# A change to a kernel

A Trainium2 kernel in Tile. Each change is traced through the code before it is run; then its result is given, and at the end why.

## The inputs

From the reference program:

~~~python
D_MODEL = 1024
BATCH = 1
SEQ = 2048
DEPTH = 1
N_META = 16
BLOCK = 128
PAD = BLOCK - N_META
HEAD_DIM = 64
SB_HEADS = 8
SB_WIDTH = SB_HEADS * HEAD_DIM
SWA_Q_HEADS = 16
SWA_KV_HEADS = 2
SWA_GROUP = SWA_Q_HEADS // SWA_KV_HEADS
SWA_WIDTH = SWA_Q_HEADS * HEAD_DIM
SWA_KV_WIDTH = SWA_KV_HEADS * HEAD_DIM
WINDOW = 128
ROPE_THETA = 10000.0
RMS_EPS = 1e-6
SPLITS = (SB_WIDTH, SB_WIDTH, SB_WIDTH, SWA_WIDTH, SWA_KV_WIDTH, SWA_KV_WIDTH, SB_WIDTH, SWA_WIDTH, D_MODEL, D_MODEL)
IN_COLS = sum(SPLITS)
kernel_name = "hybrid_stickbreak_swa_sink_gated"
_drawn_inputs = setup_inputs
def setup_inputs(seed: int = 0) -> dict:
    key = jax.random.key(seed)
    ks = jax.random.split(key, 10)
    f32 = jnp.float32
    x = jax.random.normal(ks[0], (BATCH, SEQ, D_MODEL), f32)
    meta_tokens = jax.random.normal(ks[1], (N_META, D_MODEL), f32)
    norm_gain = 1.0 + 0.02 * jax.random.normal(ks[2], (DEPTH, D_MODEL), f32)
    w_in = jax.random.normal(ks[3], (DEPTH, D_MODEL, IN_COLS), f32) * D_MODEL ** -0.5
    w_branch_sb = jax.random.normal(ks[4], (DEPTH, SB_WIDTH, D_MODEL), f32) * SB_WIDTH ** -0.5
    w_branch_swa = jax.random.normal(ks[5], (DEPTH, SWA_WIDTH, D_MODEL), f32) * SWA_WIDTH ** -0.5
    w_out = jax.random.normal(ks[6], (DEPTH, D_MODEL, D_MODEL), f32) * D_MODEL ** -0.5
    attn_sinks = jax.random.normal(ks[7], (DEPTH, SWA_Q_HEADS), f32)
    final_norm_gain = 1.0 + 0.02 * jax.random.normal(ks[8], (D_MODEL,), f32)
    return {"x": x, "meta_tokens": meta_tokens, "norm_gain": norm_gain, "w_in": w_in,
            "w_branch_sb": w_branch_sb, "w_branch_swa": w_branch_swa, "w_out": w_out,
            "attn_sinks": attn_sinks, "final_norm_gain": final_norm_gain}
def setup_inputs(seed=0):
    import zlib
    import numpy as np
    out = dict(_drawn_inputs(seed))
    spreads = {}
    factors = {'meta_tokens': 4.942, 'norm_gain': 8.0, 'attn_sinks': 8.0, 'final_norm_gain': 3.0}
    for name, (base, spread) in spreads.items():
        noise = np.random.default_rng([zlib.crc32(name.encode()), seed]).standard_normal(out[name].shape)
        drawn = base * np.exp(spread * noise) if base else spread * noise
        out[name] = __import__('jax').numpy.asarray(drawn.astype(out[name].dtype))
    for name, factor in factors.items():
        out[name] = (out[name] * factor).astype(out[name].dtype)
    return out
~~~

## The kernel

This version passes the check below. Parts that the changes do not touch are left out, as marked.

~~~python
from contextlib import ExitStack
import concourse.bass as bass
import concourse.tile as tile
from concourse import mybir
from concourse._compat import with_exitstack
F32 = mybir.dt.float32
F32R = mybir.dt.float32r
I32 = mybir.dt.int32
AF = mybir.ActivationFunctionType
ALU = mybir.AluOpType
AX = mybir.AxisListType
PSUM = bass.MemoryType.PSUM
DRAM = bass.MemoryType.DRAM
P = 128
D = 1024
KT = D // P
SEQ = 2048
NM = 16
GT = 512
RW = GT + NM
NB = SEQ // P
EPS = 1e-6
LT = 5
XS = 4
QB = 4
MID = 3
XP = (3, 7)
HS = True
SR = 1.05
ULAG = 3
AB = 6
QW = 6.0
C_SBQ, C_SBK, C_SBV, C_SWQ, C_SWK, C_SWV, C_SBZ, C_SWZ, C_GSB, C_GSW = (
    0, 512, 1024, 1536, 2560, 2688, 2816, 3328, 4352, 5376)
def f32(ap):
    return ap.bitcast(F32)
@with_exitstack
def tile_kernel(ctx, tc, x, xt, meta, metat, gain, w_in, w_sb, w_sw, w_out, sinks, fgain,
                cost, sint, ident_c, sel_c, out):
    nc = tc.nc
    V, A, G, T = nc.vector, nc.scalar, nc.gpsimd, nc.tensor
    def DMA(dst, src):
        nc.sync.dma_start(*(t.bitcast(F32) if t.dtype == F32R else t for t in (dst, src)))
    ctx.enter_context(tc.manual_schedule(engines={mybir.EngineType.PE}))
    cp = ctx.enter_context(tc.tile_pool(name="const", bufs=1, side="left"))
    dp = ctx.enter_context(tc.tile_pool(name="dram", bufs=1, space=DRAM))
    pp = ctx.enter_context(tc.tile_pool(name="ps", bufs=1, space=PSUM))
    def ps(tag):
        return pp.tile([P, 512], F32, tag=tag, name="ps_" + tag, bufs={"g": 2, "z": 2, "zm": 1, "t": 2, "o": 1}[tag])
    A.preload_act_table_set("natural_log_exp_and_others")
    ident = cp.tile([P, P], F32, name="ident")
    DMA(ident, ident_c)
    gn = cp.tile([P, KT], F32, name="gn")
    DMA(gn, gain.rearrange("o (k p) -> p (o k)", p=P))
    sel = cp.tile([P, 2, P], I32, name="sel")
    skb = cp.tile([P, 16], F32, name="skb")
    def late_consts():
        for i in range(2):
            DMA(sel[:, i, :], sel_c)
        DMA(skb, sinks.to_broadcast([P, 16]))
    vm = cp.tile([P, 4, 2, P], F32R, name="vm")
    wm = [cp.tile([P, GT], F32R, name=f"wm{i}") for i in range(2)]
    vn = cp.tile([P, 4], F32, name="vn")
    vf = cp.tile([P, 16], F32, name="vf")
    mx = cp.tile([P, KT, 48], F32R, name="mx")
    for t in (vm, mx):
        V.memset(f32(t), 0.0)
    def dram(name, shape, dt=F32):
        return dp.tile(shape, dt, tag=name, name=name)
    qd = [[dram(f"qd{p}_{g}", [2, P, GT], F32R) for g in range(4)] for p in range(4)]
    kd = [[dram(f"kd{p}_{g}", [2, P, GT + (NM if g == 3 else 0)], F32R) for g in range(4)] for p in range(4)]
    vd = [[dram(f"vd{p}_{g}", [2, P, 4, P], F32R) for g in range(4)] for p in range(4)]
    zs = [[dram(f"zs{p}_{g}", [P, GT]) for g in range(4)] for p in range(4)]
    zw = [[dram(f"zw{p}_{g}", [P, GT]) for g in range(4)] for p in range(8)]
    gs = [[dram(f"gs{p}_{g}", [P, GT]) for g in range(4)] for p in range(8)]
    gw = [[dram(f"gw{p}_{g}", [P, GT]) for g in range(4)] for p in range(8)]
    od = [[dram(f"od{p}_{g}", [P, GT]) for g in range(4)] for p in range(4)]
    ow = [[dram(f"ow{p}_{g}", [P, GT]) for g in range(4)] for p in range(8)]
    ksv = dram("ksv", [P, 4, P], F32R)
    vsv = dram("vsv", [P, 2 * P], F32R)
    vsplit, hsplit = [False], [True]
    def split(h, l, src):
        if hsplit[0]:
            A.copy(h, src)
        else:
            G.tensor_scalar(h, src, 1.0, 1.0, op0=ALU.mult, op1=ALU.mult)
        (V if vsplit[0] else G).tensor_tensor(l, src, f32(h), op=ALU.subtract)
    def evac_split(h, l, acc, scale=1.0):
        A.activation(h, acc, AF.Copy, scale=scale)
        V.scalar_tensor_tensor(l, acc, scale, f32(h), op0=ALU.mult, op1=ALU.subtract)
    def rsqrt(r, ssq, pool):
        V.tensor_scalar(ssq, ssq, 1.0 / D, EPS, op0=ALU.mult, op1=ALU.add)
        A.activation(r, ssq, AF.Ln)
        A.activation(r, r, AF.Exp, scale=-0.5)
        t = pool.tile([P, 4], F32, tag="nwt", name="nwt", bufs=2)[:r.shape[0], :r.shape[1]]
        V.tensor_tensor(t, r, r, op=ALU.mult)
        V.tensor_tensor(t, t, ssq, op=ALU.mult)
        V.tensor_scalar(t, t, -0.5, 1.5, op0=ALU.mult, op1=ALU.add)
        V.tensor_tensor(r, r, t, op=ALU.mult)
    clock = [0.0]
    def weave(main, side, ratio, credit=0.0):
        for c in main:
            clock[0] += c
            credit = min(credit + c * ratio, 6.0)
            while credit > 0:
                n = next(side, None)
                if n is None:
                    credit = float("-inf")
                    break
                if n == 0:
# ... lines 111 to 114 left out
    def chain(*gens):
        for g in gens:
            yield from g
    def drain(*gens):
        for _ in chain(*gens):
            pass
    wp = ctx.enter_context(tc.tile_pool(name="w", bufs=1, side="right"))
    kept = {}
    put_off, ready = [], {}
    def load(c0, w=w_in):
        raw = wp.tile([P, KT, P], F32, tag="raw", name="raw", bufs=2)[:, :w.shape[2], :]
        DMA(raw, w[c0 // P])
        return raw
    def weights(c0, w=w_in, raw=None):
        if c0 in ready:
            return ready.pop(c0)
        n = w.shape[2]
        wh, wl = (wp.tile([P, KT, P], F32R, tag=t, name=t, bufs=3)[:, :n, :] for t in ("wh", "wl"))
        key = w.name, c0
        if key in kept:
            for t, k in zip((wh, wl), kept.pop(key)):
                DMA(t, k)
            return wh, wl
        raw = load(c0, w) if raw is None else raw
        split(wh, wl, raw)
        kept[key] = [dram(f"{t}_{w.name}_{c0}", [P, n, P], F32R) for t in "hl"]
        for t, k in zip((wh, wl), kept[key]):
            if put_off is None:
                DMA(k, t)
            else:
                put_off.append((k, t))
        return wh, wl
    cst = ExitStack()
    def rings():
        lp = cst.enter_context(tc.tile_pool(name="cl", bufs=1, side="left"))
        return lambda dt=F32R: lp.tile([P, GT], dt, tag="L", name="ringl", bufs=32)
    def gated(src, zz, k, g, ring, stg):
        a, b = stg(), stg()
        DMA(a, src[k][g])
        DMA(b, zz[k][g])
        V.tensor_tensor(a, a, b, op=ALU.mult)
        h, l = ring(), ring()
        A.copy(h, a)
        V.tensor_tensor(l, a, f32(h), op=ALU.subtract)
        return h, l
    def finish(ringl, osw, first):
        cp = cst.enter_context(tc.tile_pool(name="wb", bufs=1, side="right"))
        banks = iter(range(1 << 30))
        def bank():
            return ps("gzt"[next(banks) % 3])
        def ringr(dt=F32R):
            return cp.tile([P, GT], dt, tag="R", name="ringr", bufs=32)
        def small(tag, bufs):
            return cp.tile([P, GT], F32, tag=tag, name=tag, bufs=bufs)
        fg = cp.tile([P, D], F32, name="fg")
        DMA(fg, fgain.to_broadcast([P, D]))
        def project(acc, ws, ox):
            nk = len(ox)
            for k in range(nk):
                (wh, wl), (h, l) = ws, ox[k]
                T.matmul(acc, lhsT=wh[:, k, :], rhs=h, start=k == 0, stop=False)
                T.matmul(acc, lhsT=wh[:, k, :], rhs=l, start=False, stop=False)
                T.matmul(acc, lhsT=wl[:, k, :], rhs=h, start=False, stop=k == nk - 1)
        for half, groups in enumerate(halves):
            part, merged, wo = {}, {}, {}
            def out_weights(k, ch):
                raw = small("a", AB)
                DMA(raw, w_out[0, k * P:(k + 1) * P, ch * GT:(ch + 1) * GT])
                h, l = wo[k, ch] = ringr(), ringr()
                A.copy(h, raw)
                V.tensor_tensor(l, raw, f32(h), op=ALU.subtract)
# ... lines 186 to 213 left out
            for g in groups:
                for t0 in range(0, 4, 2):
                    res, ssq = {}, {}
                    end = (half, g, t0) == (1, groups[1], 2)
                    for ch in range(2):
                        cs = slice(ch * GT, (ch + 1) * GT)
                        for t in (t0, t0 + 1):
                            row = g * GT + t * P
                            if ch == 0:
                                res[t] = cp.tile([P, D], F32, tag="xr", name="res", bufs=3)
# ... lines 224 to 233 left out
                            sq = cp.tile([P, GT], mybir.dt.bfloat16, tag="a", name="sq", bufs=AB)
                            if ch == 0:
                                ssq[t] = cp.tile([P, 2], F32, tag="ssq", name="ssq2", bufs=4)
                            A.activation(sq, r, AF.Square, accum_out=ssq[t][:, ch:ch + 1])
                            if end and t == 3:
                                V.tensor_tensor(r, r, fg[:, cs], op=ALU.mult)
                                if ch == 0:
                                    s0 = cp.tile([P, 1], F32, tag="rs", name="rs2", bufs=4)
                                    V.tensor_scalar(s0, ssq[t][:, 0:1], 1.0 / D, EPS, op0=ALU.mult, op1=ALU.add)
                        if (g, t0, ch) == (groups[0], 0, 0):
                            for k in range(KT):
                                out_weights(k, 1)
                    for t in (t0, t0 + 1):
                        row = g * GT + t * P
                        if end and t == 3:
                            s1 = ssq[t][:, 1:2]
                            rs, u = (cp.tile([P, 1], F32, tag="rs", name="rs2", bufs=4) for _ in range(2))
                            A.activation(rs, s1, AF.Ln, bias=s0, scale=1.0 / D)
                            A.activation(rs, rs, AF.Exp, scale=-0.5)
                            V.tensor_scalar(u, s1, 1.0 / D, s0, op0=ALU.mult, op1=ALU.add)
                            V.scalar_tensor_tensor(u, rs, rs, u, op0=ALU.mult, op1=ALU.mult)
                            V.tensor_scalar(u, u, -0.5, 1.5, op0=ALU.mult, op1=ALU.add)
                            a, b = (res[t][:, ch * GT:(ch + 1) * GT] for ch in range(2))
                            A.activation(a, a, AF.Copy, scale=rs)
                            V.tensor_scalar(b, b, rs, u, op0=ALU.mult, op1=ALU.mult)
                            DMA(out[row:row + P, GT:], b)
                            A.activation(a, a, AF.Copy, scale=u)
                            DMA(out[row:row + P, :GT], a)
                            continue
                        V.tensor_tensor(ssq[t][:, 0:1], ssq[t][:, 0:1], ssq[t][:, 1:2], op=ALU.add)
                        rs = cp.tile([P, 1], F32, tag="rs", name="rs2", bufs=4)
                        rsqrt(rs, ssq[t][:, 0:1], cp)
                        for ch in range(2):
                            cs = slice(ch * GT, (ch + 1) * GT)
                            V.scalar_tensor_tensor(res[t][:, cs], res[t][:, cs], rs, fg[:, cs], op0=ALU.mult, op1=ALU.mult)
                        DMA(out[row:row + P, :], res[t])
                if half == 0:
                    g2 = halves[1][g - groups[0]]
                    osw2.update({(k, g2): gated(ow, zw, k, g2, ringl, lambda: small("a", AB)) for k in range(8)})
            osw = osw2
    fst = ExitStack()
    xp = fst.enter_context(tc.tile_pool(name="x", bufs=1, side="right"))
    tp = fst.enter_context(tc.tile_pool(name="tmp", bufs=1, side="right"))
    xh, xl = {}, {}
    def tmp(dt=F32, rows=P):
        return tp.tile([rows, GT], dt, tag="tmp", name="tmp", bufs=7)
    def ring_x(dt=F32):
        return tp.tile([P, GT], dt, tag="xs", name="xs", bufs=XS)
    def sums():
        return tp.tile([P, 2, 4], F32, tag="ssq", name="ssq", bufs=3)
    def squares(src, rows, n):
        ssq = sums()
        for i in range(n):
            for f in range(2):
                t = ring_x()
                DMA(t[:rows], src[i * rows:(i + 1) * rows, f * GT:(f + 1) * GT])
                A.activation(t[:rows], t[:rows], AF.Square, accum_out=ssq[:rows, f, i:i + 1])
        return ssq
    def scales(ssq, rows, n, tag="rs"):
        V.tensor_tensor(ssq[:rows, 0, :n], ssq[:rows, 0, :n], ssq[:rows, 1, :n], op=ALU.add)
        rs = tp.tile([P, 4], F32, tag=tag, name="rs", bufs=2)
        rsqrt(rs[:rows, :n], ssq[:rows, 0, :n], tp)
        return rs
    def spread(rs, rows, n):
        acc = ps("t")
        for i in range(n):
            T.transpose(acc[:, i * rows:(i + 1) * rows], rs[:rows, i:i + 1].to_broadcast([rows, P]), ident[:rows, :rows])
        return acc[:, :n * rows]
    def group_scales(g, tag="rs"):
        return scales(squares(x[g * GT:(g + 1) * GT, :], P, 4), P, 4, tag)
    def scale_rows(rs, rb=None):
        if rb is None:
            rb = tp.tile([P, GT], F32, tag="rb", name="rb", bufs=1)
        A.copy(rb, spread(rs, P, 4))
        return rb
    def x_tiles(key, n):
        xh[key] = xp.tile([P, KT, GT], F32R, tag=f"xh{n}", name="xh")
        xl[key] = xp.tile([P, KT, GT], F32R, tag=f"xl{n}", name="xl")
    def normal(g, k, t, rb):
        V.scalar_tensor_tensor(t, t, gn[:, k:k + 1], rb, op0=ALU.mult, op1=ALU.mult)
        A.copy(xh[g][:, k, :], t)
        yield
        V.tensor_tensor(xl[g][:, k, :], t, f32(xh[g][:, k, :]), op=ALU.subtract)
    def prep(g, rs):
        x_tiles(g, g % 2)
        rb = scale_rows(rs)
        for k in range(KT):
            t = ring_x()
            DMA(t, xt[g, k])
            drain(normal(g, k, t, rb))
    def prep_meta(rs):
        t = ring_x()[:, :KT * NM].rearrange("p (k t) -> p k t", k=KT)
        DMA(t, metat.rearrange("(k p) t -> p k t", p=P))
        rows = spread(rs, NM, 1)
        V.tensor_tensor(t, t, gn.unsqueeze(2).to_broadcast([P, KT, NM]), op=ALU.mult)
        V.tensor_tensor(t, t, rows.unsqueeze(1).to_broadcast([P, KT, NM]), op=ALU.mult)
        yield
        A.copy(mx[:, :, 0:NM], t)
        V.tensor_tensor(mx[:, :, 32:], t, f32(mx[:, :, 0:NM]), op=ALU.subtract)
    def gemm(acc, w, g, pm=None):
        wh, wl = w
        for k in range(KT):
            T.matmul(acc, lhsT=wh[:, k, :], rhs=xh[g][:, k, :], start=k == 0, stop=False)
            T.matmul(acc, lhsT=wh[:, k, :], rhs=xl[g][:, k, :], start=False, stop=False)
            T.matmul(acc, lhsT=wl[:, k, :], rhs=xh[g][:, k, :], start=False, stop=k == KT - 1)
            if k < KT - 1 or pm is not None:
                yield 0.65
        if pm is not None:
            gemm_meta(pm, w)
    def gemm_meta(pm, w):
        for k in range(KT):
            for t in w:
                T.matmul(pm[:48, :P], lhsT=mx[:, k, :], rhs=t[:, k, :], start=k == 0 and t is w[0],
                         stop=k == KT - 1 and t is w[1])
    def meta_sum(pm):
        t = tp.tile([NM, P], F32, tag="ms", name="ms", bufs=2)
        A.copy(t, pm[32:48, :P])
        V.tensor_tensor(t, pm[0:NM, :P], t, op=ALU.add)
        return t
    def meta_cols(ms, bank="zm"):
        tr = ps(bank)
        T.transpose(tr[:, :NM], ms, ident[:NM, :NM])
        return tr[:, :NM]
    def col_tile(w, g, use, first=False, bank="g"):
        acc = ps(bank)
        pm = ps("zm") if first else None
        yield from gemm(acc, w, g, pm)
        use(g, acc, None if pm is None else meta_sum(pm))
        yield 0.65
    def sb_k(p):
        def use(g, acc, ms):
            h, l = tmp(F32R), tmp(F32R)
            evac_split(h, l, acc)
            for i, t in enumerate((h, l)):
                DMA(kd[p][g][i][:, :GT], t)
            if ms is not None:
                def later():
                    mc = meta_cols(ms, "t" if p < 2 else "zm")
                    h, l = tmp(F32R)[:, :NM], tmp(F32R)[:, :NM]
                    A.copy(h, mc)
                    V.tensor_tensor(l, mc, f32(h), op=ALU.subtract)
                    for i, t in enumerate((h, l)):
                        DMA(kd[p][3][i][:, GT:], t)
                pending.append(later)
        return weights(C_SBK + p * P), use, True
    def sb_q(p):
        def use(g, acc, ms):
            h, l = tmp(F32R), tmp(F32R)
            evac_split(h, l, acc, 0.125)
            DMA(qd[p][g][0], h)
            DMA(qd[p][g][1], l)
        return weights(C_SBQ + p * P), use, False
    def to_rows(acc, hv, lv):
        t = tmp()
        A.copy(t, acc)
        def later():
            tr = ps("zm")
            for i in range(4):
                T.transpose(tr[:, i * P:(i + 1) * P], t[:, i * P:(i + 1) * P], ident)
            evac_split(hv, lv, tr.rearrange("p (b a d) -> p b a d", b=4, a=2))
        return later
    def meta_rows(ms, hv, lv):
        mv = ms.rearrange("p (a d) -> p a d", a=2)
        A.copy(hv, mv)
        V.tensor_tensor(lv, mv, f32(hv), op=ALU.subtract)
    pending, soon, late = [], [], []
    def flush(queue):
        todo = queue[:]
        del queue[:]
        for f in todo:
            f()
    def flush_all():
        while soon or late or pending:
            for queue in (soon, late, pending):
                flush(queue)
    def sb_v(p):
        def use(g, acc, ms):
            t, d = tmp(), tmp()
            A.copy(t, acc)
            V.tensor_tensor(d[:, :GT - 1], t[:, 1:], acc[:, :GT - 1], op=ALU.subtract)
            f0 = p % 2 * 8
            A.copy(vf[:, f0 + g % 2 * 4:f0 + g % 2 * 4 + 4], t.rearrange("p (b q) -> p b q", b=4)[:, :, 0])
            def join(nxt):
                V.tensor_tensor(d[:, GT - 1:], nxt, t[:, GT - 1:], op=ALU.subtract)
                if g % 2 == 0:
                    A.copy(vn[:, p:p + 1], t[:, 0:1])
            def rows():
                tr = ps("zm")
                for i in range(4):
                    T.transpose(tr[:, i * P:(i + 1) * P], d[:, i * P:(i + 1) * P], ident)
                vt = tp.tile([P, 4, 2, P], F32R, tag="vt", name="vt", bufs=1)
                evac_split(vt[:, :, :, 0:64], vt[:, :, :, 64:128], tr.rearrange("p (b a d) -> p b a d", b=4, a=2))
                DMA(vd[p][g].rearrange("a p b d -> p b a d"), vt)
            def firsts():
                tr = ps("zm")
                T.transpose(tr[:8, :P], vf[:, f0:f0 + 8], ident)
                vb = tmp(F32R)[:8, :2 * P].rearrange("p (a d) -> p a d", a=2)
                meta_rows(tr[:8, :P], vb[:, :, 0:64], vb[:, :, 64:128])
                DMA(vm[64 + 4 * g:72 + 4 * g, p], vb)
            def meta():
                mc = meta_cols(ms)
                m = tmp()
                mv, md = m[:, :NM + 1], m[:, 32:32 + NM]
                G.memset(mv[:, NM:], 0.0)
                A.copy(mv[:, :NM], mc)
                V.tensor_tensor(md, mv[:, 1:], mv[:, :NM], op=ALU.subtract)
                join(mv[:, 0:1])
                def turned():
                    tr = ps("t")
                    T.transpose(tr[:NM, :P], md, ident)
                    meta_rows(tr[:NM, :P], vm[0:NM, p, :, 0:64], vm[0:NM, p, :, 64:128])
                    A.copy(vm[32:32 + NM, p], f32(vm[0:NM, p]))
                    rows()
                soon.append(turned)
            if ms is None:
                join(vn[:, p:p + 1] if g % 2 else vf[:, f0 + 4:f0 + 5])
            pending.append(rows if ms is None else meta)
            if g % 2 == 0:
                pending.append(lambda: late.append(firsts))
        return weights(C_SBV + p * P), use, "back"
    def gate(c0, dst, silu):
        def use(g, acc, ms):
            e = tmp()
            A.activation(e, acc, AF.Sigmoid)
            if silu:
                V.tensor_tensor(e, acc, e, op=ALU.mult)
            DMA(dst[g], e)
        return weights(c0), use, False
    def tiles_by_tile(makes, groups, meta=False):
        for mk in makes:
            w, use, wants = mk()
            for n, g in enumerate(reversed(groups) if wants == "back" else groups):
                yield from lagged(col_tile(w, g, use, meta and wants and n == 0))
    def by_group(ts, groups, meta=False, bank="g"):
        for g in groups:
            for w, use, wants in ts:
                yield from lagged(col_tile(w, g, use, meta, bank))
    def lagged(gen):
        for n, c in enumerate(gen):
            yield c
            if n in (2, 4, 6):
                flush({2: soon, 4: late, 6: pending}[n])
    def window(half, groups, sp):
        kk = sp.tile([P, 4, 9 * P], F32R, name="kk")
        vv = sp.tile([P, 9, 2, P], F32R, name="vv")
        ct = sp.tile([P, 2 * GT], F32, name="ct")
        sn = sp.tile([P, 2 * GT], F32, name="sn")
        DMA(ct, cost[:, groups[0] * GT:(groups[0] + 2) * GT])
        DMA(sn, sint[:, groups[0] * GT:(groups[0] + 2) * GT])
        if half == 0:
            cm = sp.tile([P, NM], F32, name="cm")
            sm = sp.tile([P, NM], F32, name="sm")
            DMA(cm, cost[:, SEQ:])
            DMA(sm, sint[:, SEQ:])
            V.memset(f32(kk[:, :, 8 * P:]), 0.0)
            V.memset(f32(vv[:, 8]), 0.0)
        else:
            DMA(kk[:, :, 8 * P:], ksv)
            DMA(vv[:, 8].rearrange("p a d -> p (a d)"), vsv)
        def rope(acc, c, s, t, u, scale):
            for o in range(0, P, 64):
                A.activation(u[o:o + 32], acc[o + 32:o + 64], AF.Copy, scale=scale)
                A.activation(u[o + 32:o + 64], acc[o:o + 32], AF.Copy, scale=scale)
            V.scalar_tensor_tensor(t, acc, scale, c, op0=ALU.mult, op1=ALU.mult)
            V.tensor_tensor(u, u, s, op=ALU.mult)
            G.tensor_tensor(t, t, u, op=ALU.add)
        def put_k(t, c0, n):
            cs = slice(c0, c0 + n)
            for a in range(2):
                r = slice(64 * a, 64 * a + 64)
                o = slice(64 - 64 * a, 128 - 64 * a)
                for d in (r, o):
                    A.copy(kk[d, 2 * a, cs], t[r])
                for d in (r, o):
                    V.tensor_tensor(kk[d, 2 * a + 1, cs], t[r], f32(kk[r, 2 * a, cs]), op=ALU.subtract)
        def cols(n):
            return slice(n * GT, (n + 1) * GT)
        def sw_k():
            def use(g, acc, ms):
                n = g - groups[0]
                t = tmp()
                rope(acc, ct[:, cols(n)], sn[:, cols(n)], t, tmp(), 1.0)
                put_k(t, n * GT, GT)
                if ms is not None:
                    def later():
                        t, u = (tmp()[:, :NM] for _ in range(2))
                        rope(meta_cols(ms), cm, sm, t, u, 1.0)
                        put_k(t, 8 * P, NM)
                    pending.append(later)
            return weights(C_SWK), use, True
        def sw_v():
            def use(g, acc, ms):
                n = g - groups[0]
                rows = to_rows(acc, vv[:, 4 * n:4 * n + 4, :, 0:64], vv[:, 4 * n:4 * n + 4, :, 64:128])
                def later():
                    rows()
                    if ms is not None:
                        meta_rows(ms, vv[:NM, 8, :, 0:64], vv[:NM, 8, :, 64:128])
                    if half == 0 and n == 0:
                        DMA(ksv, kk[:, :, 0:P])
                        DMA(vsv, vv[:, 0].rearrange("p a d -> p (a d)"))
                pending.append(later)
            return weights(C_SWV), use, True
        qs = {}
        def sw_q(p):
            def use(g, acc, ms):
                n = g - groups[0]
                t = tmp()
                rope(acc, ct[:, cols(n)], sn[:, cols(n)], t, tmp(), 0.125)
                q = sp.tile([P, 2, GT], F32R, tag="q", name="q", bufs=QB)
                for a in range(2):
                    r = slice(64 * a, 64 * a + 64)
                    o = slice(64 - 64 * a, 128 - 64 * a)
                    A.copy(q[r, a, :], t[r])
                    V.tensor_tensor(q[o, a, :], t[r], f32(q[r, a, :]), op=ALU.subtract)
                qs[p, g] = q, clock[0] + QW
            return weights(C_SWQ + p * P), use, False
        def scores(s, g, i, st):
            kv = s // 2
            blk = 4 * (g - groups[0]) + i
            sc = sp.tile([P, 4, P + 1], F32, tag="sc", name="sc", bufs=4)
# ... lines 555 to 569 left out
            nm, den = (sp.tile([P, 4], F32, tag=t, name=t, bufs=2) for t in ("nm", "den"))
# ... lines 571 to 577 left out
        def differences(b):
            w = tmp().rearrange("p (b a d) -> p b a d", b=2, a=2)
            V.tensor_tensor(w, f32(vv[:, b:b + 2]), f32(vv[:, b + 1:b + 3]), op=ALU.subtract)
            t = tmp()[:, :2 * P].rearrange("p (b a d) -> p b a d", b=2, a=2)
            V.tensor_tensor(t, w[:, :, :, 0:64], w[:, :, :, 64:], op=ALU.add)
            d = ring_x(F32R).rearrange("p (b a d) -> p b a d", b=2, a=2)
            A.copy(d[:, :, :, 0:64], t)
            V.tensor_tensor(d[:, :, :, 64:], t, f32(d[:, :, :, 0:64]), op=ALU.subtract)
            dv.extend([d[:, 0], d[:, 1]])
        def turn(s, g, i, st):
            tr = ps("t")
            for hh in range(4):
                T.transpose(tr[:, hh * P:(hh + 1) * P], st["sc"][:, hh, :P], ident)
            ph, pl, ch, cl = (sp.tile([P, 4, P], F32R, tag=t, name=t, bufs=1) for t in ("ph", "pl", "ch", "cl"))
            evac_split(ph, pl, tr.rearrange("p (a k) -> p a k", a=4))
            for full, cur in ((ph, ch), (pl, cl)):
                G.affine_select(out=cur, in_=f32(full), pattern=[[0, 4], [-1, P]],
                                compare_op=ALU.is_ge, fill=0.0, base=0, channel_multiplier=1)
            st["p"] = (ph, pl, ch, cl)
        def values(s, g, i, st):
            kv = s // 2
            blk = 4 * (g - groups[0]) + i
            if i == 0:
                os_[0] = sp.tile([P, 2, GT], F32, tag="os", name="os", bufs=1)
# ... lines 602 to 618 left out
        def attend():
            units = [(s, g, i, {}) for s in range(4) for g in groups for i in range(4)]
            n = len(units)
            for u in range(n + ULAG):
                if u >= ULAG:
                    turn(*units[u - ULAG])
                yield 1.25
                if u < n:
                    last = 2 * units[u][0] + 1, units[u][1]
                    while last not in qs or (clock[0] < qs[last][1] and not ending):
                        yield 0
                    scores(*units[u])
                    if u < 4:
                        differences(2 * u)
                    yield 0.9
                if u >= ULAG:
                    values(*units[u - ULAG])
        return sw_k, sw_v, sw_q, attend, ending
    def stick(groups, bp):
# ... lines 638 to 645 left out
        def load_kv(h, g):
            p, a = divmod(h, 2)
            r = slice(64 * a, 64 * a + 64)
            if h not in kt:
                kt[h] = bp.tile([P, (4 - groups[0]) * GT + NM], F32R, tag="k", name="kt", bufs=2)
            for c in range(g, 4):
# ... lines 652 to 657 left out
                v = vc[h, c] = bp.tile([P, 4, P], F32R, tag="v", name="vc", bufs=5)
                DMA(v, vd[p][c][a])
        def load_q(h, g):
            p, a = divmod(h, 2)
            r = slice(64 * a, 64 * a + 64)
            q1 = bp.tile([P, GT], F32R, tag="q1", name="q1", bufs=2)
            q2 = bp.tile([P, GT], F32R, tag="q2", name="q2", bufs=2)
            for t in range(2):
                DMA(q1[64 * t:64 * t + 64], qd[p][g][t][r])
                DMA(q2[64 * t:64 * t + 64], qd[p][g][1 - t][r])
            return q1, q2
        state = {}
        def row(h, g, n, j):
# ... lines 671 to 682 left out
            zm = ps("zm") if own else None
# ... lines 684 to 688 left out
            r = bp.tile([P, RW], F32, tag="row", name="row", bufs=12)
# ... lines 690 to 699 left out
        def turn(h, g, n, i):
            i = 3 - i if n == 0 else i
            nr = i + 1 if n == 0 else 4
            tr = ps("t")
            for j in range(nr):
                k0 = (i - j) % 4 * P
                T.transpose(tr[:, j * P:(j + 1) * P], rows_of[h, g, n - (j > i), j][:, k0:k0 + P], ident)
            m = nr * P
            wh = bp.tile([P, GT], F32R, tag="wh", name="wth", bufs=3)
            wl = bp.tile([P, GT], F32R, tag="wl", name="wtl", bufs=3)
            evac_split(wh[:, :m], wl[:, :m], tr[:, :m])
            av_todo.append((h, g, vc[h, g + n][:, i, :], wh[:, :m], wl[:, :m], n == 0 and i == 3, i == (0 if g == 3 else 3) and g + n == 3))
        def turn_meta(h, g):
            p, a = divmod(h, 2)
            tr = ps("zm")
            for j in range(4):
                T.transpose(tr[:NM, j * P:(j + 1) * P], rows_of[h, g, 3 - g, j][:, GT - P * j:GT - P * j + NM], ident)
            w = wm[g % 2]
            evac_split(w[0:NM], w[32:32 + NM], tr[:NM])
            av_todo.append((h, g, vm[:, p, a, :], w, None, False, False))
        def values():
# ... lines 721 to 726 left out
            for r in (wh, wl):
                if r is not None:
                    T.matmul(o[:, :n], lhsT=v, rhs=r, start=first and r is wh, stop=last and r is wl)
            if last:
                p, a = divmod(h, 2)
                t = tmp(rows=64)
                A.copy(t, o[64:128])
                V.tensor_tensor(t, o[0:64], t, op=ALU.add)
                DMA(od[p][g][64 * a:64 * a + 64], t)
            return 0.22 if wl is None else 0.43
        steps = [(h, g, n, j) for h in range(8) for g in reversed(groups) for n in range(4 - g) for j in range(4)]
        n = len(steps)
        turned = []
        for s in range(n + LT + 3):
            if s < n:
                row(*steps[s])
                yield 0.45
            t = s - LT
            if 0 <= t < n:
                if sum(steps[t][1:3]) == steps[t][3] == 3:
                    turn_meta(*steps[t][:2])
                    turned.append(s)
                    yield 0.43
                turn(*steps[t])
                turned.append(s)
                yield 0.43
            while av_todo and turned[0] < s - 1:
                del turned[0]
                yield values()
    sbt = [lambda p=p, f=f: f(p) for f, p in ((sb_k, 0), (sb_k, 1), (sb_q, 0), (sb_v, 0), (sb_v, 1), (sb_q, 1),
                                              (sb_k, 2), (sb_v, 2), (sb_q, 2), (sb_k, 3), (sb_v, 3), (sb_q, 3))]
    gts = ([lambda p=p: gate(C_SBZ + p * P, zs[p], True) for p in range(4)]
           + [lambda p=p: gate(C_SWZ + p * P, zw[p], True) for p in range(8)]
           + [lambda p=p: gate(C_GSB + p * P, gs[p], False) for p in range(8)]
           + [lambda p=p: gate(C_GSW + p * P, gw[p], False) for p in range(8)])
    halves = ([2, 3], [0, 1])
    g0, g1 = halves[0]
    with (tc.tile_pool(name="start", bufs=1, side="left") as bp,
          tc.manual_schedule(engines={mybir.EngineType.DVE, mybir.EngineType.Activation, mybir.EngineType.SP})):
        hsplit[0] = vsplit[0] = True
        raws, accs, ms = [], {}, [None] * 3
        def unscaled(g, k, t):
            DMA(t, xt[g, k])
            uh, ul = xh["u", g][:, k, :], xl["u", g][:, k, :]
            A.activation(uh, t, AF.Copy, scale=gn[:, k:k + 1])
            V.scalar_tensor_tensor(ul, t, gn[:, k:k + 1], f32(uh), op0=ALU.mult, op1=ALU.subtract)
        def wide(g, i):
            t = bp.tile([P, D], F32, tag="row0", name="row0", bufs=3)
            DMA(t, x[g * GT + i * P:g * GT + (i + 1) * P, :])
            return t
        def square(t, ssq, i, f=0):
            A.activation(t, t, AF.Square, accum_out=ssq[:, f, i:i + 1])
        def products(g, n, tag):
            accs[g, n] = ps(tag)
            drain(gemm(accs[g, n], ts[n][0], ("u", g)))
        def meta_product(n):
            pm = ps("zm")
            gemm_meta(pm, ts[n][0])
            ms[n] = meta_sum(pm)
        def out_of(g, n, rb):
            t = tmp()
            V.tensor_tensor(t, accs[g, n], rb, op=ALU.mult)
            yield
            ts[n][1](g, t, ms[n] if g == g0 else None)
        def in_turns(*gens):
            live = list(gens)
            while live:
                live = [i for i in live if next(i, i) is not i]
        ssq0, ssq1 = sums(), sums()
        for t in (ssq0, ssq1):
            V.memset(t, 0.0)
        ts = [sbt[0]()]
        x_tiles(("u", g0), 1)
        for k in range(KT):
            raws.append(bp.tile([P, GT], F32, tag="raw0", name="raw0", bufs=KT))
            unscaled(g0, k, raws[k])
        ts.append(sbt[2]())
        ssm = squares(meta, NM, 1)
        ts.append(sbt[1]())
        products(g0, 0, "g")
        products(g0, 1, "g")
        metas = prep_meta(scales(ssm, NM, 1))
        next(metas)
        def blocks(g):
            r = slice(g * GT + 3 * P, (g + 1) * GT)
            ts = [(wide(g, i), i, 0) for i in range(3)] + [(ring_x(), 3, f) for f in range(2)]
            for t, i, f in ts[3:]:
                DMA(t, x[r, f * GT:(f + 1) * GT])
            return ts
        for t, i, f in blocks(g0):
            square(t, ssq0, i, f)
        drain(metas)
        rs = scales(ssq0, P, 4)
        products(g0, 2, "z")
        xh["u", g1] = bp.tile([P, KT, GT], F32R, tag="uh", name="uh")
        xl["u", g1] = bp.tile([P, KT, GT], F32R, tag="ul", name="ul")
        for k in range(KT):
            if k == 2:
                rb0 = scale_rows(rs, bp.tile([P, GT], F32, tag="rb0", name="rb0"))
            unscaled(g1, k, bp.tile([P, GT], F32, tag="raw1", name="raw1", bufs=4) if k < 4 else tmp())
        products(g1, 0, "z")
        x_tiles(g0, 0)
        todo = blocks(g1)
        raw2 = [load(c) for c in (C_SWK, C_SWV)]
        for k, t in put_off:
            DMA(k, t)
        del put_off[:]
        for k in range(0, KT, 2):
            if k == 6:
                hsplit[0] = False
                ready.update({c: weights(c, raw=raw) for c, raw in zip((C_SWK, C_SWV), raw2)})
            in_turns(*(normal(g0, j, raws[j], rb0) for j in (k, k + 1)))
            if k == 2:
                meta_product(0)
            for t, i, f in todo[:2]:
                square(t, ssq1, i, f)
            del todo[:2]
        products(g1, 1, "o")
        rs = scales(ssq1, P, 4)
        meta_product(2)
        new = [ring_x() for _ in range(4)]
        for k, t in enumerate(new):
            DMA(t, xt[g1, k])
        products(g1, 2, "t")
        rb1 = scale_rows(rs)
        in_turns(*(out_of(g0, n, rb0) for n in range(3)))
        x_tiles(g1, 1)
        for k in range(4, KT):
            new.append(ring_x())
            DMA(new[k], xt[g1, k])
        for k in range(0, KT, 2):
            in_turns(*(normal(g1, j, new[j], rb1) for j in (k, k + 1)))
        for k, t in put_off:
            DMA(k, t)
        in_turns(*(out_of(g1, n, rb1) for n in range(3)))
    put_off = None
    held = pending[:]
    del pending[:]
    for half, groups in enumerate(halves):
        with tc.tile_pool(name=f"swa{half}", bufs=1, side="left") as sp:
            m = half == 0
            vsplit[0] = True
            if not m:
                ts = [mk() for mk in sbt[:3]]
                rs = rs1
            if not m:
                prep(groups[1], rs)
                drain(by_group(ts, groups[:1]), by_group(ts, groups[1:]))
            if m:
                late_consts()
            sw_k, sw_v, sw_q, attend, ending = window(half, groups, sp)
            q = [[lambda p=p: sw_q(p) for p in (2 * s, 2 * s + 1)] for s in range(4)]
            steps = [(s, g) for s in range(4) for g in groups]
            if m:
                ws = [sw_k(), sw_v()]
                drain(by_group(ws, groups[:1]))
                pending.extend(held)
                drain(by_group(ws, groups[1:], True, "z"))
            else:
                drain(tiles_by_tile([sw_k, sw_v], groups))
            drain(tiles_by_tile(q[0], groups[:1]), tiles_by_tile(sbt[3:4], groups, m))
            main = chain(*[chain(tiles_by_tile(q[s], [g]), tiles_by_tile(sbt[3 + j:4 + j], groups, m))
                           for j, (s, g) in enumerate(steps) if j], tiles_by_tile([sbt[11], *gts[:3]], groups, m))
            side = attend()
            weave(main, side, 4 * 2.15 / 20.8 * SR)
            ending.append(1)
            drain(side)
            flush_all()
        with tc.tile_pool(name=f"sb{half}", bufs=1, side="left") as bp:
            vsplit[0] = False
            side = stick(groups, bp)
            drain(tiles_by_tile(gts[3:4], groups))
            rest = 25 if half == 0 else 23
            cost_sb = 8 * sum(4 * (4 - g) for g in groups) * 1.31 + 16 * 0.75
            ratio = cost_sb / ((rest - 4) * 10.4)
            left = weave(tiles_by_tile(gts[4:14], groups), side, ratio)
            if half == 0:
                rs0, rs1 = (group_scales(g) for g in halves[1])
            weave(tiles_by_tile(gts[14:rest], groups), side, ratio, left)
            drain(side)
        if half == 0:
            ts = [mk() for mk in gts[rest:]]
            drain(by_group(ts, groups[:1]), by_group(ts[:1], groups[1:]))
            prep(halves[1][0], rs0)
            drain(by_group(ts[1:], groups[1:]))
        else:
            ringl = rings()
            osw = {}
            todo = [(k, g) for g in halves[0] for k in range(8)]
            for mk in gts[rest:]:
                if mk is gts[-1]:
                    with tc.manual_schedule(engines={mybir.EngineType.Activation}):
                        drain(tiles_by_tile([mk], groups))
                        A.preload_act_table_set("natural_log_exp_and_others")
                else:
                    drain(tiles_by_tile([mk], groups))
                for k, g in todo[:4]:
                    osw[k, g] = gated(ow, zw, k, g, ringl, tmp)
                del todo[:4]
            for k, g in todo:
                osw[k, g] = gated(ow, zw, k, g, ringl, tmp)
    first = weights(0, w_sw)
    fst.close()
    finish(ringl, osw, first)
    cst.close()
_OUT = (2048, 1024)
def kernel(**inputs):
    import numpy as np
    import concourse.bacc as bacc
    from concourse.bass_utils import run_bass_kernel_spmd
    a = {k: np.asarray(v) for k, v in inputs.items()}
    half = 32
    inv = np.power(10000.0, (-np.arange(half, dtype=np.float32) / np.float32(half)).astype(np.float64)).astype(np.float32)
    pos = np.arange(SEQ + NM - 1, -1, -1, dtype=np.float32)
    ang = (pos[None, :] * inv[:, None]).astype(np.float64)
    sin = np.sin(ang).astype(np.float32)
    q = np.arange(P)
    def col_tiles(w):
        return w.reshape(w.shape[0] // P, P, w.shape[1] // P, P).transpose(2, 1, 0, 3)
    arrays = {
# ... lines 947 to 957 left out
        "cost": np.tile(np.cos(ang).astype(np.float32), (4, 1)),
        "sint": np.tile(np.concatenate([-sin, sin]), (2, 1)),
# ... lines 960 to 964 left out
    args = [nc.dram_tensor(f"in_{k}", v.shape, mybir.dt.from_np(v.dtype), kind="ExternalInput").ap()
            for k, v in arrays.items()]
    args.append(nc.dram_tensor("out_0", _OUT, F32, kind="ExternalOutput").ap())
# ... lines 968 to 972 left out
~~~

## The check

Each version is built for the chip and then run in the instruction-level simulator with its race detector on. The run must end, and the outputs must be finite and agree with the reference within bounds. A version can fail by a data race, a semaphore race, a deadlock, NaN or inf, wrong values, a read of memory that it has not written, or a refusal by the build. The simulator fills memory that was never written with NaN and refuses most reads of bytes that still belong to an earlier tile. Tile gives a tile its slot at its first write; tiles of one tag take their slots in the order in which the code first writes them, while other ready work may be reordered; a deadlock over slots is found when the kernel is built.

## Change 1, to the kernel above

~~~diff
--- before.py
+++ after.py
@@ -88,10 +88,11 @@
     def evac_split(h, l, acc, scale=1.0):
         A.activation(h, acc, AF.Copy, scale=scale)
         V.scalar_tensor_tensor(l, acc, scale, f32(h), op0=ALU.mult, op1=ALU.subtract)
-    def rsqrt(r, ssq, pool):
+    def rsqrt(r, ssq, pool, mid=lambda: None):
         V.tensor_scalar(ssq, ssq, 1.0 / D, EPS, op0=ALU.mult, op1=ALU.add)
         A.activation(r, ssq, AF.Ln)
         A.activation(r, r, AF.Exp, scale=-0.5)
+        mid()
         t = pool.tile([P, 4], F32, tag="nwt", name="nwt", bufs=2)[:r.shape[0], :r.shape[1]]
         V.tensor_tensor(t, r, r, op=ALU.mult)
         V.tensor_tensor(t, t, ssq, op=ALU.mult)
@@ -289,10 +290,10 @@
                 DMA(t[:rows], src[i * rows:(i + 1) * rows, f * GT:(f + 1) * GT])
                 A.activation(t[:rows], t[:rows], AF.Square, accum_out=ssq[:rows, f, i:i + 1])
         return ssq
-    def scales(ssq, rows, n, tag="rs"):
+    def scales(ssq, rows, n, tag="rs", mid=lambda: None):
         V.tensor_tensor(ssq[:rows, 0, :n], ssq[:rows, 0, :n], ssq[:rows, 1, :n], op=ALU.add)
         rs = tp.tile([P, 4], F32, tag=tag, name="rs", bufs=2)
-        rsqrt(rs[:rows, :n], ssq[:rows, 0, :n], tp)
+        rsqrt(rs[:rows, :n], ssq[:rows, 0, :n], tp, mid)
         return rs
     def spread(rs, rows, n):
         acc = ps("t")
@@ -354,9 +355,9 @@
         tr = ps(bank)
         T.transpose(tr[:, :NM], ms, ident[:NM, :NM])
         return tr[:, :NM]
-    def col_tile(w, g, use, first=False, bank="g"):
+    def col_tile(w, g, use, first=False, bank="g", mbank="zm"):
         acc = ps(bank)
-        pm = ps("zm") if first else None
+        pm = ps(mbank) if first else None
         yield from gemm(acc, w, g, pm)
         use(g, acc, None if pm is None else meta_sum(pm))
         yield 0.65
@@ -464,10 +465,10 @@
             w, use, wants = mk()
             for n, g in enumerate(reversed(groups) if wants == "back" else groups):
                 yield from lagged(col_tile(w, g, use, meta and wants and n == 0))
-    def by_group(ts, groups, meta=False, bank="g"):
+    def by_group(ts, groups):
         for g in groups:
-            for w, use, wants in ts:
-                yield from lagged(col_tile(w, g, use, meta, bank))
+            for w, use, _ in ts:
+                yield from lagged(col_tile(w, g, use))
     def lagged(gen):
         for n, c in enumerate(gen):
             yield c
@@ -485,8 +486,8 @@
             sm = sp.tile([P, NM], F32, name="sm")
             DMA(cm, cost[:, SEQ:])
             DMA(sm, sint[:, SEQ:])
-            V.memset(f32(kk[:, :, 8 * P:]), 0.0)
-            V.memset(f32(vv[:, 8]), 0.0)
+            G.memset(f32(kk[:, :, 8 * P:]), 0.0)
+            G.memset(f32(vv[:, 8]), 0.0)
         else:
             DMA(kk[:, :, 8 * P:], ksv)
             DMA(vv[:, 8].rearrange("p a d -> p (a d)"), vsv)
@@ -783,11 +784,10 @@
             pm = ps("zm")
             gemm_meta(pm, ts[n][0])
             ms[n] = meta_sum(pm)
-        def out_of(g, n, rb):
+        def scaled(g, n, rb):
             t = tmp()
             V.tensor_tensor(t, accs[g, n], rb, op=ALU.mult)
-            yield
-            ts[n][1](g, t, ms[n] if g == g0 else None)
+            return t
         def in_turns(*gens):
             live = list(gens)
             while live:
@@ -821,9 +821,8 @@
         xh["u", g1] = bp.tile([P, KT, GT], F32R, tag="uh", name="uh")
         xl["u", g1] = bp.tile([P, KT, GT], F32R, tag="ul", name="ul")
         for k in range(KT):
-            if k == 2:
-                rb0 = scale_rows(rs, bp.tile([P, GT], F32, tag="rb0", name="rb0"))
             unscaled(g1, k, bp.tile([P, GT], F32, tag="raw1", name="raw1", bufs=4) if k < 4 else tmp())
+        rb0 = scale_rows(rs, bp.tile([P, GT], F32, tag="rb0", name="rb0"))
         products(g1, 0, "z")
         x_tiles(g0, 0)
         todo = blocks(g1)
@@ -831,34 +830,44 @@
         for k, t in put_off:
             DMA(k, t)
         del put_off[:]
+        x_tiles(g1, 1)
+        new = []
+        outs = {}
+        def last_weights(n):
+            c = (C_SWK, C_SWV)[n]
+            ready[c] = weights(c, raw=raw2[n])
         for k in range(0, KT, 2):
+            if k == 4:
+                outs[g0, 0] = scaled(g0, 0, rb0)
             if k == 6:
                 hsplit[0] = False
-                ready.update({c: weights(c, raw=raw) for c, raw in zip((C_SWK, C_SWV), raw2)})
+                outs[g0, 1] = scaled(g0, 1, rb0)
+                rs = scales(ssq1, P, 4, mid=lambda: last_weights(0))
             in_turns(*(normal(g0, j, raws[j], rb0) for j in (k, k + 1)))
             if k == 2:
                 meta_product(0)
             for t, i, f in todo[:2]:
                 square(t, ssq1, i, f)
             del todo[:2]
+            for j in (k, k + 1):
+                new.append(bp.tile([P, GT], F32, tag="raw0", name="raw0", bufs=KT))
+                DMA(new[j], xt[g1, j])
+        last_weights(1)
         products(g1, 1, "o")
-        rs = scales(ssq1, P, 4)
         meta_product(2)
-        new = [ring_x() for _ in range(4)]
-        for k, t in enumerate(new):
-            DMA(t, xt[g1, k])
         products(g1, 2, "t")
         rb1 = scale_rows(rs)
-        in_turns(*(out_of(g0, n, rb0) for n in range(3)))
-        x_tiles(g1, 1)
-        for k in range(4, KT):
-            new.append(ring_x())
-            DMA(new[k], xt[g1, k])
+        vsplit[0] = False
+        ready[C_SWQ] = weights(C_SWQ)
+        for k, t in put_off:
+            DMA(k, t)
+        outs[g0, 2] = scaled(g0, 2, rb0)
+        for n in range(3):
+            ts[n][1](g0, outs[g0, n], ms[n])
+        for n in range(3):
+            outs[g1, n] = scaled(g1, n, rb1)
         for k in range(0, KT, 2):
             in_turns(*(normal(g1, j, new[j], rb1) for j in (k, k + 1)))
-        for k, t in put_off:
-            DMA(k, t)
-        in_turns(*(out_of(g1, n, rb1) for n in range(3)))
     put_off = None
     held = pending[:]
     del pending[:]
@@ -878,13 +887,21 @@
             q = [[lambda p=p: sw_q(p) for p in (2 * s, 2 * s + 1)] for s in range(4)]
             steps = [(s, g) for s in range(4) for g in groups]
             if m:
-                ws = [sw_k(), sw_v()]
-                drain(by_group(ws, groups[:1]))
+                (wk, use_k, _), (wv, use_v, _), (wq, use_q, _) = sw_k(), sw_v(), sw_q(0)
+                drain(col_tile(wk, g0, use_k), col_tile(wv, g0, use_v))
+                held[:], pending[:] = pending[:], held[:]
+                drain(lagged(col_tile(wq, g0, use_q, bank="z")))
                 pending.extend(held)
-                drain(by_group(ws, groups[1:], True, "z"))
+                for n in range(3):
+                    ts[n][1](g1, outs[g1, n], None)
+                drain(lagged(col_tile(wk, g1, use_k, True, "o", "t")))
+                soon.extend(pending)
+                del pending[:]
+                drain(col_tile(wv, g1, use_v, True, "z", "t"))
+                drain(tiles_by_tile(q[0][1:], groups[:1]))
             else:
-                drain(tiles_by_tile([sw_k, sw_v], groups))
-            drain(tiles_by_tile(q[0], groups[:1]), tiles_by_tile(sbt[3:4], groups, m))
+                drain(tiles_by_tile([sw_k, sw_v], groups), tiles_by_tile(q[0], groups[:1]))
+            drain(tiles_by_tile(sbt[3:4], groups, m))
             main = chain(*[chain(tiles_by_tile(q[s], [g]), tiles_by_tile(sbt[3 + j:4 + j], groups, m))
                            for j, (s, g) in enumerate(steps) if j], tiles_by_tile([sbt[11], *gts[:3]], groups, m))
             side = attend()
~~~

### Trace

1. The diff, hunk by hunk.
- `rsqrt` and `scales` gain a callback `mid`, called after the Exp and before the `nwt` tile.
- `col_tile` gains `mbank`, the PSUM tag of `pm`. `by_group` loses `meta` and `bank`.
- `window`: the zero fills of `kk[:, :, 8 * P:]` and `vv[:, 8]` move from V to G.
- `out_of` becomes `scaled`, returning a `tmp` tile (7 slots) to be consumed later.
- `rb0` is made after all eight `unscaled(g1, ...)` instead of at k == 2.
- The main loop: `x_tiles(g1, 1)` earlier; `scaled(g0, 0)` at k=4, `scaled(g0, 1)` and `scales(ssq1)` at k=6; SWK weights inside `mid`, SWV after the loop; `new` takes tag `raw0` (8 slots) instead of `xs`.
- The tail: SWQ weights into `ready`; g0 results used; three g1 results parked in `outs`.
- Half 0: hand-ordered `col_tile`s on banks g, z, o, t, with `held`, `pending` and `soon` moved by hand.

2. Is `ssq1` complete at k=6? `blocks(g1)` returns 3 wide and 2 half blocks, 5 entries. `todo[:2]` takes 2 at k=0, 2 at k=2, and the last at k=4. The k=6 test stands at the top of the trip, so all five Squares are already issued. `ssq1` was zeroed by `V.memset(t, 0.0)`, so the half column never accumulated for i<3 is 0, not NaN.

3. Weight tags `wh`/`wl`, 3 slots: K0, Q0, K1, then SWK, SWV, SWQ.
SWK needs the slot of K0, whose last readers are `products(g1, 0, "z")` and `meta_product(0)` at k=2, plus the spills sent out before the loop. All precede k=6.
SWV is written by `last_weights(1)`, yet Q0 is still to be read by `products(g1, 1, "o")`, which comes after it in the code. Can that be a cycle? G writes `wh` (`hsplit` is False), V then subtracts (`vsplit` is True), so V stalls until PE ends that product. The product needs `xh["u", g1]`, written before the loop, and bank o, not used before. Neither depends on a later V instruction, so PE proceeds and V is freed. No cycle.
SWQ needs K1, last read by `products(g1, 2, "t")`, emitted earlier.

4. `mid` in the middle of `rsqrt`. V order is: scale `ssq`, subtract for SWK, then `nwt`. The subtract waits for G, which waits for the raw load (before the loop on SP) and K0's release (PE). `meta_product(0)` waits for `mx`, filled by `drain(metas)`. Nothing there needs `rs` of g1, so the insertion adds delay only.

5. `new` in `raw0`. The ninth tile needs `raws[0]` free; its last reads are in `normal(g0, 0, ...)`, just before `new.append(...)`. The same holds for each pair up to j=7. SP is in manual order and blocks on V at each; the inputs of the loop (`blocks(g1)`, `raw2`) were loaded earlier on SP, so SP holds back nothing V needs. The pool `start` is still open when `normal(g1, j, new[j], rb1)` reads them.
`x_tiles(g1, 1)` reuses tag xh1 of `("u", g0)`. Its first write is in that last loop, and the g0 products are over.

6. The `tmp` tag, first in `start`. Tiles 1-4 are the raws of k=4..7; 5, 6, 7 are the g0 results. The three `use` calls write tiles 8-13: four take the raw slots, tile 12 takes the slot of `outs[g0, 0]`, consumed in call 0, and tile 13 that of `outs[g0, 1]`. Tile 14 takes the slot of `outs[g0, 2]`; 15 and 16 wait for the stores of 8 and 9. Those stores follow the `put_off` stores on SP, which wait for G's SWQ split, which waits for PE only. No instruction in that chain waits for tile 15.

7. `tmp` in half 0. Tiles 14-16 stay live, and the `t` of `to_rows` for SWV g0 (19) joins them: four live, three free. `rope` needs two at a time. The two `sb_k` laters need two each and are released by their stores. The g1 `use` calls need two each while releasing 14, 15, 16 in turn. Tile 19 is released by transposes inside the SWK g1 tile, whose PE work needs only `xh[g1]`, bank o and weights. So the pool never runs dry with a waiter behind it.

8. The queues. After `start`, `held` is the K0 and K1 laters (n=1 gets `ms[1]` None). The drains of SWK g0 and SWV g0 have no `lagged`; `use_v` appends one later. The swap evaluates its right side first, so `pending` holds the K laters and `held` the SWV one. `lagged` over SWQ flushes at n=6 of yields 0..7, so the K laters run. `pending.extend(held)` restores the SWV later, run at n=6 of SWK g1. Its n is 0, so it saves `kk[:, :, 0:P]` and `vv[:, 0]`, both written by then. The SWK meta later goes to `soon` and runs at n=2 of sw_q(1); the SWV g1 later runs at n=6 there. Is any read of meta keys earlier? `attend` starts afterwards, so none is seen. The hidden lines of `scores` and `values` do not alter that order.

9. The `ms` tag, 2 slots: K0 and K1 are read by `meta_cols` in the SWQ tile; SWK and SWV take the slots in g1; the next, from `sb_v(0)`, comes after sw_q(1) flushed both.

10. PSUM. Accs of `start`: g, g, z, z, o, t. All six are read by `scaled`. SWK g0 and SWV g0 take g, SWQ takes z, SWK g1 takes o after `scaled(g1, 1)`, SWV g1 takes z. The t tag, 2 slots, is written in PE order: spread, meta_cols twice, `pm` of SWK, `pm` of SWV. Each earlier one has a reader already emitted. `gemm_meta` starts its own `pm` bank with `start=k == 0 and t is w[0]`; `wk` is the tuple from `weights`, so the identity test holds. The Trainium skill, on PSUM, says a start clears bits over the bank's written quadrants; acc and `pm` sit in separate banks, so neither loses its sum.

11. Operands. `G.memset` writes SBUF only; the Trainium skill, in its GPSIMD reference, bars that engine from PSUM, and no PSUM operand is passed. Tile orders the overlap with `put_k` and `meta_rows`. `scaled` has one PSUM input. `evac_split` on an SBUF `acc` starts both inputs at partition 0. The remaining `by_group` calls pass two arguments.

12. SWQ weights are used again at (0, g1) through `kept`. The spill is in `put_off`, sent after the split and before `put_off = None`, so the DRAM copy is written before it is read. `attend` needs `qs[1, g0]`, set by `q[0][1:]`, and `qs[0, g0]` by `use_q`.

13. Weighing. No new read precedes its writer, no slot wait closes a cycle, and no space grows. The riskiest access is the write of SWV's weights ahead of the last read of Q0's. It is closed by `products(g1, 1, "o")` depending on nothing later on V. The parked `outs[g1, n]` come next, closed by three free slots. The forecast is a pass.

Verdict before the run: it passes the check (chance of passing: 87 in 100).

### Result

The version passed the check.

## Why change 1 passed

A near version deadlocked:

~~~text
DeadlockException: Deadlock detected!
Tile sc_1685 (needed by I-1686, InstTensorCopy from kernel.py::559) is waiting for a slot of tag 'sc' (without tag= or offset=, a tile's tag is its name) of pool 'swa0' (bufs=4); all of that tag's slots are held by sc_1338, sc_1423, sc_1500, sc_1567.
Tile ms_1002 (needed by I-1003, InstTensorCopy from kernel.py::351) is waiting for a slot of tag 'ms' (without tag= or offset=, a tile's tag is its name) of pool 'tmp' (bufs=2); all of that tag's slots are held by ms_620, ms_706.
[cut]
~~~

From that version to this one:

~~~diff
--- before.py
+++ after.py
@@ -832,7 +832,5 @@
         del put_off[:]
         x_tiles(g1, 1)
-        new = [f32(xl[g1][:, k, :]) for k in range(KT)]
-        for k, t in enumerate(new):
-            DMA(t, xt[g1, k])
+        new = []
         outs = {}
         def last_weights(n):
@@ -852,4 +850,7 @@
                 square(t, ssq1, i, f)
             del todo[:2]
+            for j in (k, k + 1):
+                new.append(bp.tile([P, GT], F32, tag="raw0", name="raw0", bufs=KT))
+                DMA(new[j], xt[g1, j])
         last_weights(1)
         products(g1, 1, "o")
@@ -888,5 +889,8 @@
             if m:
                 (wk, use_k, _), (wv, use_v, _), (wq, use_q, _) = sw_k(), sw_v(), sw_q(0)
-                drain(col_tile(wk, g0, use_k), col_tile(wv, g0, use_v), col_tile(wq, g0, use_q, bank="z"))
+                drain(col_tile(wk, g0, use_k), col_tile(wv, g0, use_v))
+                held[:], pending[:] = pending[:], held[:]
+                drain(lagged(col_tile(wq, g0, use_q, bank="z")))
+                pending.extend(held)
                 for n in range(3):
                     ts[n][1](g1, outs[g1, n], None)
@@ -896,5 +900,4 @@
                 drain(col_tile(wv, g1, use_v, True, "z", "t"))
                 drain(tiles_by_tile(q[0][1:], groups[:1]))
-                pending.extend(held)
             else:
                 drain(tiles_by_tile([sw_k, sw_v], groups), tiles_by_tile(q[0], groups[:1]))
~~~

The tightest point is the `ms` tag in pool `tmp`, which has two slots. `meta_product(0)` and `meta_product(2)` fill both, and each slot is freed only when the K later runs its transpose in `meta_cols`. PE runs in code order under `manual_schedule`.

In this version `held[:], pending[:] = pending[:], held[:]` puts the K laters into `pending`. `drain(lagged(col_tile(wq, g0, use_q, bank="z")))` then flushes them at n=6. Both transposes therefore precede `col_tile(wk, g1, use_k, True, "o", "t")`, whose `meta_sum` needs a third `ms` tile.

The near version ran SWQ without `lagged` and put `pending.extend(held)` after `q[0][1:]`. SWK's `meta_sum` then needed a slot while both were held, as the message says of `ms_1002` against `ms_620` and `ms_706`; that these two belong to K0 and K1 is likely. SWK's own later transposes that third tile, and on PE it precedes the transposes that free the slots, so the wait is circular. The `sc_1685` wait is likely downstream, since `sc` slots are freed by transposes behind the same PE order. The deciding rule, slots freed by their readers and PE in code order, comes from the code and the message. The near version was never built, so it did not run at all.

On a chip. No chip run of this version is shown, and a pass in the simulator leaves that open.

The trace in hindsight. The forecast was right. Step 9 decided it, with step 8: K0 and K1 are read "by `meta_cols` in the SWQ tile", before SWK and SWV take the two slots, and the near version deadlocks without that. Step 8's count holds: SWQ yields n=0..7 and flushes at 6.

Step 6 is false in "waits for PE only": SWQ's split also waits for its raw load, whose slot, of two, is freed by SWK's split on G and V. Its conclusion stands. Step 7 is too short in "needs only `xh[g1]`, bank o and weights": the SWK g1 matmuls also read `xl[g1]`, and the transposes of tile 19 write bank zm. Its conclusion stands too, since none of these waits for a later `tmp` tile.

Step 13 named the SWV weights as riskiest, while the tighter wait was the `ms` one of step 9. Step 8 mentions the hidden lines of `scores` and `values` but rests on the printed order. The pass settles the `tmp`, `ms` and weight slot doubts for the build.

To carry over. When deferred callbacks are moved between queues on an engine kept in code order, list each small tag whose slots those callbacks free, and check that every freeing read is emitted before the first later instruction on that engine that depends on a new tile of that tag.
